# A change to a kernel

A Trainium2 kernel in Tile for eight cores. Each change is traced through the code before it is run; then its result is given, and at the end why.

## The reference

~~~python
import math
import jax, jax.numpy as jnp
from jax import lax
import numpy as np
D_MODEL = 1024
BATCH = 1
SEQ = 512
DEPTH = 2
N_MIXERS = 2
HEAD_DIM = 64
V_DIM = 2 * HEAD_DIM
N_HEADS = D_MODEL // V_DIM
QK_WIDTH = N_HEADS * 2 * HEAD_DIM
V_WIDTH = N_HEADS * V_DIM
ROT_DIM = HEAD_DIM // 4
ROPE_THETA = 500000.0
Q_BLOCK = 128
CONV_WIDTH = 3
CONV_DIM = D_MODEL
D_FF = 4 * D_MODEL
EPS = 1e-6
N_ATTN = (DEPTH + 1) // 2
N_CONV = DEPTH // 2
kernel_name = "hybrid_diffattn_shortconv_sandwich"
def rmsnorm(x, g):
    xf = x.astype(jnp.float32)
    y = xf * lax.rsqrt(jnp.mean(xf * xf, axis=-1, keepdims=True) + EPS)
    return (y * g.astype(jnp.float32)).astype(x.dtype)
def rope_tables(seq_len):
    pos = jnp.arange(seq_len, dtype=jnp.float32)
    inv_freq = ROPE_THETA ** (-jnp.arange(0, ROT_DIM, 2, dtype=jnp.float32) / ROT_DIM)
    ang = pos[:, None] * inv_freq[None, :]
    return jnp.cos(ang), jnp.sin(ang)
def apply_partial_rope(t, cos, sin):
    half = ROT_DIM // 2
    x1 = t[..., :half].astype(jnp.float32)
    x2 = t[..., half:ROT_DIM].astype(jnp.float32)
    c = cos[None, :, None, None, :]
    s = sin[None, :, None, None, :]
    rot = jnp.concatenate([x1 * c - x2 * s, x2 * c + x1 * s], axis=-1).astype(t.dtype)
    return jnp.concatenate([rot, t[..., ROT_DIM:]], axis=-1)
def lambda_init_fn(layer_idx):
    return 0.8 - 0.6 * math.exp(-0.3 * layer_idx)
def diff_attention(x, w_qkv, w_o, lq1, lk1, lq2, lk2, subln_g, lambda_init):
    B, S, _ = x.shape
    qkv = x @ w_qkv
    q = qkv[..., :QK_WIDTH].reshape(B, S, N_HEADS, 2, HEAD_DIM)
    k = qkv[..., QK_WIDTH:2 * QK_WIDTH].reshape(B, S, N_HEADS, 2, HEAD_DIM)
    v = qkv[..., 2 * QK_WIDTH:].reshape(B, S, N_HEADS, V_DIM)
    cos, sin = rope_tables(S)
    q = apply_partial_rope(q, cos, sin) * (HEAD_DIM ** -0.5)
    k = apply_partial_rope(k, cos, sin)
    lam = (jnp.exp(jnp.sum(lq1.astype(jnp.float32) * lk1.astype(jnp.float32)))
           - jnp.exp(jnp.sum(lq2.astype(jnp.float32) * lk2.astype(jnp.float32)))
           + lambda_init)
    n_blocks = S // Q_BLOCK
    qb = q.reshape(B, n_blocks, Q_BLOCK, N_HEADS, 2, HEAD_DIM).transpose(1, 0, 2, 3, 4, 5)
    k32 = k.astype(jnp.float32)
    key_pos = jnp.arange(S)
    def block(args):
        q_i, i = args
        s = jnp.einsum('bqhcd,bkhcd->bhcqk', q_i.astype(jnp.float32), k32)
        q_pos = i * Q_BLOCK + jnp.arange(Q_BLOCK)
        mask = key_pos[None, :] <= q_pos[:, None]
        s = jnp.where(mask, s, -jnp.inf)
        p = jax.nn.softmax(s, axis=-1)
        a = p[:, :, 0] - lam * p[:, :, 1]
        return jnp.einsum('bhqk,bkhe->bqhe', a.astype(v.dtype), v)
    o = lax.map(block, (qb, jnp.arange(n_blocks)))
    o = o.transpose(1, 0, 2, 3, 4).reshape(B, S, N_HEADS, V_DIM)
    o = rmsnorm(o, subln_g) * (1.0 - lambda_init)
    return o.reshape(B, S, V_WIDTH) @ w_o
def short_conv(x, w_in, conv_w, w_out):
    h = x @ w_in
    b_gate = h[..., :CONV_DIM]
    c_gate = h[..., CONV_DIM:2 * CONV_DIM]
    u = c_gate * h[..., 2 * CONV_DIM:]
    up = jnp.pad(u, ((0, 0), (CONV_WIDTH - 1, 0), (0, 0)))
    S = x.shape[1]
    y = (conv_w[0] * up[:, 0:S] + conv_w[1] * up[:, 1:S + 1] + conv_w[2] * up[:, 2:S + 2])
    return (b_gate * y) @ w_out
def sq_relu_mlp(x, w_up, w_down):
    return jnp.square(jax.nn.relu(x @ w_up)) @ w_down
def setup_float32(seed: int = 0) -> dict:
    key = jax.random.key(0)
    ks = jax.random.split(key, 20)
    f32 = jnp.float32
    D = D_MODEL
    def nrm(k, shape, scale):
        return jax.random.normal(k, shape, f32) * scale
    return {
        "x": nrm(ks[0], (BATCH, SEQ, D), 1.0),
        "attn_w_qkv": nrm(ks[1], (N_ATTN, D, 2 * QK_WIDTH + V_WIDTH), D ** -0.5),
        "attn_w_o": nrm(ks[2], (N_ATTN, V_WIDTH, D), V_WIDTH ** -0.5),
        "attn_lambda_q1": nrm(ks[3], (N_ATTN, HEAD_DIM), 0.1),
        "attn_lambda_k1": nrm(ks[4], (N_ATTN, HEAD_DIM), 0.1),
        "attn_lambda_q2": nrm(ks[5], (N_ATTN, HEAD_DIM), 0.1),
        "attn_lambda_k2": nrm(ks[6], (N_ATTN, HEAD_DIM), 0.1),
        "attn_subln_g": 1.0 + nrm(ks[7], (N_ATTN, V_DIM), 0.02),
        "conv_w_in": nrm(ks[8], (N_CONV, D, 3 * CONV_DIM), D ** -0.5),
        "conv_w": nrm(ks[9], (N_CONV, CONV_WIDTH, CONV_DIM), CONV_WIDTH ** -0.5),
        "conv_w_out": nrm(ks[10], (N_CONV, CONV_DIM, D), CONV_DIM ** -0.5),
        "mlp_w_up": nrm(ks[11], (DEPTH, D, D_FF), D ** -0.5),
        "mlp_w_down": nrm(ks[12], (DEPTH, D_FF, D), D_FF ** -0.5),
        "norm_mixer_pre": 1.0 + nrm(ks[13], (DEPTH, D), 0.02),
        "norm_mixer_post": 1.0 + nrm(ks[14], (DEPTH, D), 0.02),
        "norm_mlp_pre": 1.0 + nrm(ks[15], (DEPTH, D), 0.02),
        "norm_mlp_post": 1.0 + nrm(ks[16], (DEPTH, D), 0.02),
    }
def reference_float32(x, attn_w_qkv, attn_w_o, attn_lambda_q1, attn_lambda_k1, attn_lambda_q2,
              attn_lambda_k2, attn_subln_g, conv_w_in, conv_w, conv_w_out, mlp_w_up,
              mlp_w_down, norm_mixer_pre, norm_mixer_post, norm_mlp_pre, norm_mlp_post):
    for i in range(DEPTH):
        h = rmsnorm(x, norm_mixer_pre[i])
        j = i // N_MIXERS
        if i % N_MIXERS == 0:
            m = diff_attention(h, attn_w_qkv[j], attn_w_o[j], attn_lambda_q1[j],
                               attn_lambda_k1[j], attn_lambda_q2[j], attn_lambda_k2[j],
                               attn_subln_g[j], lambda_init_fn(i))
        else:
            m = short_conv(h, conv_w_in[j], conv_w[j], conv_w_out[j])
        x = x + rmsnorm(m, norm_mixer_post[i])
        h = rmsnorm(x, norm_mlp_pre[i])
        x = x + rmsnorm(sq_relu_mlp(h, mlp_w_up[i], mlp_w_down[i]), norm_mlp_post[i])
    return x
_drawn_inputs = setup_float32
def setup_float32(seed=0):
    import zlib
    import numpy as np
    out = dict(_drawn_inputs(seed))
    spreads = {}
    factors = {'attn_lambda_q2': 64.0,
     'attn_subln_g': 7.956,
     'norm_mlp_pre': 2.735,
     'norm_mlp_post': 3.34,
     'norm_mixer_post': 2.91}
    for name, (base, spread) in spreads.items():
        noise = np.random.default_rng([zlib.crc32(name.encode()), seed]).standard_normal(out[name].shape)
        drawn = base * np.exp(spread * noise) if base else spread * noise
        out[name] = __import__('jax').numpy.asarray(drawn.astype(out[name].dtype))
    for name, factor in factors.items():
        out[name] = (out[name] * factor).astype(out[name].dtype)
    return out
def setup_inputs():
    return {k: jnp.asarray(v).astype(jnp.bfloat16) for k, v in setup_float32(0).items()}
def reference(**inputs):
    out = reference_float32(**{k: v.astype(jnp.float32) for k, v in inputs.items()})
    return jax.tree.map(lambda v: v.astype(jnp.bfloat16), out)
~~~

## The kernel

This version passes the check below.

~~~python
import math
import numpy as np
import concourse.bass as bass
from concourse import mybir
D = 1024
SEQ = 512
EPS = 1e-6
LAMBDA_INIT = 0.8 - 0.6 * math.exp(0.0)
ROT = 16
THETA = 500000.0
HEAD_DIM = 64
GROUPS = [list(range(8))]
AF = mybir.ActivationFunctionType
ALU = mybir.AluOpType
BF = mybir.dt.bfloat16
F32 = mybir.dt.float32
AX = mybir.AxisListType
def input_shard_spec():
    every = ("core_a", "core_b", "hbm")
    return {
        "mlp_w_up": (None, None, every),
        "mlp_w_down": (None, every, None),
        "conv_w": (None, None, every),
    }
def _np_bf16():
    import ml_dtypes
    return ml_dtypes.bfloat16
def kernel(tc, ins, outs):
    nc = tc.nc
    out = outs[0]
    ident_np = np.eye(128, dtype=np.float32)
    mask_np = np.where(np.arange(128)[None, :] > np.arange(128)[:, None], -1e30, 0.0)
    sel_np = (np.arange(128)[:, None] % 32 == np.arange(128)[None, :] % 32).astype(np.float32)
    pos = np.arange(SEQ, dtype=np.float32)
    inv = (np.float32(THETA) ** (-np.arange(0, ROT, 2, dtype=np.float32) / ROT)).astype(np.float32)
    ang = (pos[:, None] * inv[None, :]).astype(np.float32)
    cos, sin = np.cos(ang).T, np.sin(ang).T
    ctab, stab = np.ones((128, SEQ), np.float32), np.zeros((128, SEQ), np.float32)
    swap_np = np.zeros((128, 128), np.float32)
    for base in (0, HEAD_DIM):
        ctab[base : base + 8] = ctab[base + 8 : base + 16] = cos
        stab[base : base + 8], stab[base + 8 : base + 16] = -sin, sin
        for e in range(8):
            swap_np[base + e, base + 8 + e] = swap_np[base + 8 + e, base + e] = 1.0
    red_np = np.zeros((128, 2, 32), np.float32)
    for p in range(128):
        for T in range(2):
            red_np[p, T, 16 * T + p % 16] = 1.0
    cb_np = np.concatenate([ident_np, mask_np, swap_np, red_np.reshape(128, 64)], axis=1).astype(_np_bf16())
    ct_np = np.concatenate([ctab, stab], axis=1).astype(_np_bf16())
    cf_np = np.concatenate([sel_np, ident_np], axis=1)
    cb_dram = nc.inline_tensor(cb_np, name="const_bf")
    ct_dram = nc.inline_tensor(ct_np, name="const_rope")
    cf_dram = nc.inline_tensor(cf_np, name="const_f32")
    pid = nc.sync.partition_id()
    ET = mybir.EngineType
    with (
        tc.sbuf_pool(name="w", bufs=1) as wp,
        tc.sbuf_pool(name="work", bufs=2) as sp,
        tc.psum_pool(name="mm", bufs=7) as pmm,
        tc.psum_pool(name="keep", bufs=1) as pkeep,
        tc.manual_schedule(),
    ):
        def const_tile(shape, dt, name):
            return wp.tile(shape, dt, name=name)
        def bank(name, shape=(128, 512), dt=F32):
            return pmm.tile(list(shape), dt, name=name, tag="mm")
        def mm(*args, **kw):
            return nc.tensor.matmul(*args, **kw)
        def follow(d, inst):
            tc.add_manual_dep(
                d.ins, inst.ins.name,
                mybir.DependencyInfo(mybir.DependencyClass.Sync, mybir.DependencyReason.DATA),
                reason="loads keep pace with the work",
            )
        def load(dst, src, after=None):
            d = nc.sync.dma_start(out=dst, in_=src)
            for inst in after or ():
                follow(d, inst)
        mhalf = const_tile([128, 1], F32, "mhalf")
        nc.vector.memset(mhalf[:], -0.5)
        x_rows = ins["x"][0].rearrange("(c s) (q d) -> c q s d", c=2, q=4)
        def load_x(c):
            nc.sync.dma_start(out=xs[c][:], in_=x_rows[c][:, bass.ds(pid * 32, 32)])
        def load_qkv(s, after=None):
            load(
                wqkv[:, :, 128 * s : 128 * s + 128],
                ins["attn_w_qkv"][0].rearrange("(k p) f -> p k f", p=128)[:, :, bass.ds(pid * 128 + 1024 * s, 128)],
                after,
            )
        def load_gain_rows(w, n, eng=nc.sync):
            eng.dma_start(out=grow[w][:], in_=ins[n].rearrange("l (k p) -> (l k) p", p=128))
        xs = [const_tile([128, 256], BF, f"xs{c}") for c in range(2)]
        wqkv = const_tile([128, 8, 384], BF, "wqkv")
        grow = [const_tile([16, 128], BF, f"grow{w}") for w in range(2)]
        cb = const_tile([128, 448], BF, "cb")
        ident, maskb, swap = cb[:, 0:128], cb[:, 128:256], cb[:, 256:384]
        red = cb[:, 384:448].rearrange("p (T m) -> p T m", T=2)
        ct = const_tile([128, 2, SEQ], BF, "ct")
        cf = const_tile([128, 256], F32, "cf")
        sel, identf = cf[:, 0:128], cf[:, 128:256]
        nc.scalar.dma_start(out=cb[:], in_=cb_dram[:, :])
        nc.scalar.dma_start(out=cf[:], in_=cf_dram[:, :])
        load_gain_rows(0, "norm_mixer_pre", nc.scalar)
        warm = const_tile([128, 1], F32, "warm")
        nc.scalar.activation(warm[:], mhalf[:], AF.Exp)
        load_x(0)
        load_qkv(0)
        load_x(1)
        load_qkv(1)
        lamv = const_tile([128, 4, 64], BF, "lamv")
        for i, n in enumerate(("attn_lambda_q1", "attn_lambda_k1", "attn_lambda_q2", "attn_lambda_k2")):
            nc.sync.dma_start(out=lamv[:, i, :], in_=ins[n][0:1, :].broadcast_to([128, 64]))
        subg = const_tile([128, 1], BF, "subg")
        post = {n: const_tile([128, 2, 256], BF, n) for n in ("norm_mixer_post", "norm_mlp_post")}
        wo = const_tile([128, 8, 1024], BF, "wo")
        w_mix = [wo, wo]
        wup = [const_tile([128, 8, 512], BF, f"wup{l}") for l in range(2)]
        wdn = [const_tile([128, 4, 1024], BF, f"wdn{l}") for l in range(2)]
        win = const_tile([128, 8, 384], BF, "win")
        cw = const_tile([128, 3], BF, "cw")
        def post_gains(name):
            src = ins[name][:, :].rearrange("l (q c) -> q l c", q=4)
            for l in range(2):
                yield 0.2, (post[name][:, l, :], src[:, l].unsqueeze(1).broadcast_to([4, 32, 256]))
        def load_rows(t, src):
            n, width = t.shape[1], t.shape[2]
            step = 1024 // width
            for k in range(0, n, step):
                yield 0.78, (t[:, k : k + step], src.rearrange("(k p) f -> p k f", p=128)[:, k : k + step])
        def late_loads():
            rope = ct_dram[:, :].rearrange("p (a b) -> p a b", a=2)
            win_src = ins["conv_w_in"][0].rearrange("(k p) f -> p k f", p=128)
            wdn0 = list(load_rows(wdn[0], ins["mlp_w_down"][0]))
            wup1 = list(load_rows(wup[1], ins["mlp_w_up"][1]))
            wdn1 = list(load_rows(wdn[1], ins["mlp_w_down"][1]))
            wout = list(load_rows(wo, ins["conv_w_out"][0]))
            yield "agx0"
            yield 0.4, (ct[:, :, 0:256], rope[:, :, 0:256])
            yield 0.0, "rope0"
            yield 1.46, (
                wqkv[:, :, 256:384],
                ins["attn_w_qkv"][0].rearrange("(k p) f -> p k f", p=128)[:, :, bass.ds(pid * 128 + 2048, 128)],
            )
            yield 0.0, "v"
            yield "agx1"
            yield 0.4, (ct[:, :, 256:512], rope[:, :, 256:512])
            yield 0.0, "rope1"
            yield 0.08, (subg[:], ins["attn_subln_g"].rearrange("a e -> e a"))
            yield 0.04, (grow[1][:], ins["norm_mlp_pre"].rearrange("l (k p) -> (l k) p", p=128))
            yield 0.0, "gains"
            yield from load_rows(wo, ins["attn_w_o"][0])
            yield from post_gains("norm_mixer_post")
            yield 0.0, "mix0"
            yield "o0"
            yield from load_rows(wup[0], ins["mlp_w_up"][0])
            yield 0.0, "up0"
            yield from wdn0[0:1]
            yield "agm00"
            yield from wdn0[1:4]
            yield 0.0, "down0"
            yield "o1"
            yield from post_gains("norm_mlp_post")
            yield 0.0, "post"
            for s in range(3):
                for h in range(2):
                    yield 0.73, (
                        win[:, 4 * h : 4 * h + 4, 128 * s : 128 * s + 128],
                        win_src[:, 4 * h : 4 * h + 4, bass.ds(pid * 128 + 1024 * s, 128)],
                    )
            yield 0.2, (cw[:], ins["conv_w"][0].rearrange("k p -> p k"))
            yield 0.0, "conv"
            yield "rs0011"
            yield from wout
            yield 0.0, "mix1"
            yield "rb0"
            yield from wup1[0:3]
            yield "agc1"
            yield "y0"
            yield from wup1[3:4]
            yield 0.0, "up1"
            yield from wdn1[0:2]
            yield "rb1"
            yield from wdn1[2:4]
            yield 0.0, "down1"
        ag = [
            [[const_tile([128, 8, 128], BF, f"ag{s}{c}{j}") for j in range(2)] for c in range(2)] for s in range(3)
        ]
        agx = [[const_tile([128, 4, 8, 32], BF, f"agx{c}{j}") for j in range(2)] for c in range(2)]
        rb = [const_tile([128, 8, 32], F32, f"rb{c}") for c in range(2)]
        a2a = [[const_tile([128, 8, 32], BF, f"a2a{s}{c}") for c in range(2)] for s in range(2)]
        rs = [
            [[const_tile([128, 2, 512], BF, f"rs{l}{c}{h}") for h in range(2)] for c in range(2)] for l in range(2)
        ]
        fin = [const_tile([128, 8, 256], BF, f"fin{c}") for c in range(2)]
        shared = [t[:] for grp in (*(a for b in ag for a in b), *agx, rb, *a2a, *(a for b in rs for a in b), fin) for t in grp]
        zeros = const_tile([128, 512], BF, "zeros")
        nc.vector.memset(zeros[:], 0.0)
        keep = pkeep.tile([128, 512], F32, name="keep")
        ones = const_tile([32, 128], F32, "ones")
        nc.vector.memset(ones[:], 1.0)
        u = const_tile([128, 2 + SEQ], BF, "u")
        nc.vector.memset(u[:, 0:2], 0.0)
        gpre = const_tile([128, 2, 2, 8], F32, "gpre")
        lamp = const_tile([128, 2, 64], F32, "lamp")
        lamq = lamv[:].rearrange("p (a b) e -> p a b e", b=2)
        neglam = const_tile([128, 1], F32, "neglam")
        lamdiag = const_tile([128, 128], F32, "lamdiag")
        subg8 = const_tile([128, 1], F32, "subg8")
        cdiag = [const_tile([128, 128], BF, f"cd{k}") for k in range(3)]
        free = {"PE": 0.6, "ACT": 0.0, "DVE": 0.0, "POOL": 0.0, "DMA": 0.0}
        lag = {"PE": 0.2, "ACT": 0.08, "DVE": 0.08, "POOL": 0.08}
        now, end = [0.0], [0.0]
        events = {}
        procs = []
        running = [None]
        def spawn(gen, prio=0.0, wait=0.0, slack=0.0):
            procs.append({"g": gen, "t": max(now[0], end[0]) + wait, "e": None, "p": prio, "s": slack, "n": len(procs)})
        def spend(engine, dur):
            free[engine] = max(free[engine], now[0]) + dur
            end[0] = max(end[0], free[engine] + lag[engine])
        def idle(engine):
            return max(0.0, free[engine] - end[0])
        def then():
            now[0] = end[0]
        def sent(dur):
            free["DMA"] = max(free["DMA"], end[0] + 0.6) + dur
            return free["DMA"] + 0.5
        def mark(name, at=None):
            events[name] = end[0] if at is None else at
        def priority(x, slack=0.0):
            running[0]["p"], running[0]["s"] = x, slack
        def start_of(p):
            t = p["t"] if p["e"] is None else max(p["t"], events.get(p["e"], float("inf")))
            return max(t, free["PE"]) if p["p"] >= 1 else t
        def drive():
            live = list(procs)
            while live:
                p = min(live, key=lambda p: (start_of(p) + p["s"], p["p"], p["n"]))
                at = start_of(p)
                assert at < float("inf"), [p["e"] for p in live]
                while at - free["PE"] > (0.5 if at < 40 else 0.75):
                    mm(keep[:], zeros[:, 0:128], zeros[:], start=True, stop=True)
                    free["PE"] += 0.43 if free["PE"] < 4.5 else 0.27
                known = len(procs)
                now[0] = end[0] = at
                p["e"], running[0] = None, p
                try:
                    r = next(p["g"])
                except StopIteration:
                    live.remove(p)
                else:
                    p["t"] = end[0]
                    if isinstance(r, str):
                        p["t"], p["e"] = now[0], r
                    elif r is not None:
                        p["t"] += r
                live.extend(procs[known:])
        def small(name, n=1):
            return sp.tile([128, n], F32, name=name, bufs=6)
        def power(v, r=None):
            r = small("rstd") if r is None else r
            nc.gpsimd.tensor_tensor(r[:], v, mhalf[:], ALU.pow)
            spend("POOL", 0.51)
            return r
        def square_sum(src, n=256, scale=1.0):
            junk = sp.tile([128, n], BF, name=f"junk{n}", bufs=1 if n > 256 else 2)
            ss = small("ss")
            nc.scalar.activation(junk[:], src, AF.Square, scale=scale, accum_out=ss[:])
            spend("ACT", 0.2 + n * 0.00085)
            return ss
        def same_token(ss):
            ps = bank("pss")
            mm(ps[:, 0:1], sel, ss[:], start=True, stop=True)
            spend("PE", 0.14)
            return ps[:, 0:1]
        def prescale(a, name):
            a2 = const_tile([128, 1], F32, name + "q")
            nc.vector.tensor_scalar(a2[:], a[:], a[:], 1.0 / D, ALU.mult, ALU.mult)
            spend("DVE", 0.13)
            return a, a2
        def cores(ap):
            return ap.rearrange("p (R t) -> p R t", R=8)
        def gathered(slots, q, j):
            return slots[j][:].rearrange("p R (q r) -> p q R r", q=4)[:, q]
        def every(c, q, j):
            return agx[c][j][:, q].rearrange("p R r -> p (R r)")
        KK = [(q, j) for j in range(2) for q in range(4)]
        def transpose_gains(w):
            gp = bank("pg", (128, 512), BF)
            nc.tensor.transpose(gp[:, 0:16], grow[w][:], ident[0:16, 0:16])
            spend("PE", 0.1)
            yield
            nc.vector.tensor_copy(gpre[:, w].rearrange("p b c -> p (b c)"), gp[:, 0:16])
            spend("DVE", 0.1)
        def prepare():
            yield 3.0
            yield from transpose_gains(0)
            mark("gpre")
            yield max(0.0, 7.3 - now[0])
            nc.gpsimd.tensor_tensor(lamp[:], lamq[:, :, 0, :], lamq[:, :, 1, :], ALU.mult)
            lams = const_tile([128, 2], F32, "lams")
            nc.vector.tensor_reduce(lams[:], lamp[:], AX.X, ALU.add)
            spend("POOL", 0.3)
            then()
            spend("DVE", 0.2)
            yield
            lame = const_tile([128, 2], F32, "lame")
            nc.scalar.activation(lame[:], lams[:], AF.Exp)
            spend("ACT", 0.1)
            yield
            nc.vector.scalar_tensor_tensor(
                neglam[:], lame[:, 1:2], -LAMBDA_INIT, lame[:, 0:1], ALU.add, ALU.subtract
            )
            spend("DVE", 0.1)
            yield
            nc.vector.tensor_scalar(lamdiag[:], identf, neglam[:], None, ALU.mult)
            spend("DVE", 0.17)
            mark("lambda")
            yield "loaded gains"
            nc.vector.tensor_scalar(subg8[:], subg[:], 1.0 - LAMBDA_INIT, None, ALU.mult)
            spend("DVE", 0.1)
            mark("subg")
            yield from transpose_gains(1)
        gate = {}
        def launched(name, inst):
            gate[name] = inst
            mark("sent " + name)
        def loader():
            after, done = [], 0.0
            for item in late_loads():
                if isinstance(item, str):
                    yield "sent " + item
                    after.append(gate[item])
                    free["DMA"] = max(free["DMA"], now[0] + 1.3)
                elif isinstance(item[1], str):
                    mark("loaded " + item[1], done + 0.95)
                else:
                    load(*item[1], after)
                    after = []
                    free["DMA"] += item[0]
                    done = free["DMA"]
        def prepare_conv():
            yield "agm01"
            yield "loaded conv"
            cwf = const_tile([128, 3], F32, "cwf")
            nc.vector.tensor_copy(cwf[:], cw[:])
            for k in range(3):
                nc.vector.tensor_scalar(cdiag[k][:], ident, cwf[:, k : k + 1], None, ALU.mult)
            spend("DVE", 0.6)
        def prepare_x(c, at):
            yield at
            ss = square_sum(xs[c][:])
            yield
            ps = same_token(ss)
            yield
            v = small("var")
            nc.vector.tensor_scalar(v[:], ps, 1.0 / D, EPS, ALU.mult, ALU.add)
            spend("DVE", 0.07)
            yield
            r = power(v[:])
            yield
            xn = sp.tile([128, 256], BF, name="xb")
            nc.vector.tensor_scalar(xn[:], xs[c][:], r[:], None, ALU.mult)
            spend("DVE", 0.2)
            yield
            yield "gpre"
            yield from send_rows(xn, 0, 0, agx[c], f"agx{c}")
        qkT = const_tile([128, 2, SEQ], BF, "qkT")
        qT, kT = qkT[:, 0, :], qkT[:, 1, :]
        vs = [const_tile([128, 2, 128], BF, f"v{c}") for c in range(2)]
        o_send = [const_tile([128, 8, 32], BF, f"osend{c}") for c in range(2)]
        y_send = [const_tile([128, 8, 32], BF, f"ysend{c}") for c in range(2)]
        def qkv(c):
            tok = slice(256 * c, 256 * c + 256)
            yield f"agx{c}"
            if c == 1:
                yield "rope01"
            qk = sp.tile([128, 512], BF, name="qk")
            def evacuate(s, ps):
                cols = slice(256 * s, 256 * s + 256)
                nc.scalar.activation(qk[:, cols], ps[:, 0:256], AF.Copy, scale=HEAD_DIM ** -0.5 if s == 0 else 1.0)
                spend("ACT", 0.27)
                mark(f"qk{c}{s}")
                yield
                yield f"loaded rope{c}"
                if c == 1:
                    yield "dg1"
                pr = bank("pr")
                mm(pr[:, 0:256], swap, qk[:, cols], start=True, stop=True)
                t1 = sp.tile([128, 256], BF, name="t1")
                t2 = sp.tile([128, 256], BF, name="t2")
                nc.vector.tensor_tensor(t1[:], qk[:, cols], ct[:, 0, tok], ALU.mult)
                spend("PE", 0.13)
                spend("DVE", 0.2)
                yield
                nc.vector.tensor_tensor(t2[:], pr[:, 0:256], ct[:, 1, tok], ALU.mult)
                spend("DVE", 0.34)
                yield
                nc.vector.tensor_tensor(qkT[:, s, tok], t1[:], t2[:], ALU.add)
                spend("DVE", 0.2)
                mark(f"rope{c}{s}")
            for s in range(2):
                ps = bank("pqk")
                yield max(0.0, 6.0 + 1.5 * s - now[0])
                for n, (q, j) in enumerate(KK):
                    mm(
                        ps[:, 0:256], wqkv[:, 2 * q + j, 128 * s : 128 * s + 128], every(c, q, j),
                        start=n == 0, stop=n == 7,
                    )
                    if n % 2 == 1:
                        spend("PE", 0.263)
                        if n < 7:
                            yield -0.2
                spawn(evacuate(s, ps))
                yield -0.2
        def values(c):
            yield f"qk{c}1"
            yield "loaded v"
            yield max(0.0, 10.0 - now[0])
            pv = bank("pv")
            for T in range(2):
                for n, (q, j) in enumerate(KK):
                    mm(
                        pv[:, 128 * T : 128 * T + 128],
                        every(c, q, j)[:, 128 * T : 128 * T + 128], wqkv[:, 2 * q + j, 256:384],
                        start=n == 0, stop=n == 7,
                    )
                    if n % 4 == 3:
                        spend("PE", 0.263)
                        yield -0.2
            yield 0.2
            if c == 0:
                nc.scalar.activation(vs[c][:].rearrange("p a b -> p (a b)"), pv[:, 0:256], AF.Copy)
                spend("ACT", 0.26)
            else:
                nc.vector.tensor_copy(vs[c][:].rearrange("p a b -> p (a b)"), pv[:, 0:256])
                spend("DVE", 0.34)
            mark(f"v{c}")
        def attend(i):
            n = 128 * (i + 1)
            yield f"rope{i // 2}0"
            yield f"rope{i // 2}1"
            if i >= 2:
                yield "pt0"
                yield "pt1"
            s, nm = (sp.tile([128, 2], F32, name=x, bufs=4) for x in ("s", "nm"))
            sc = [bank("sc0"), bank("sc1")]
            for c in range(2):
                lo = 64 * c
                mm(
                    sc[c][:, 0:n], qT[lo : lo + 64, 128 * i : 128 * i + 128], kT[lo : lo + 64, 0:n],
                    start=True, stop=False, skip_group_check=True,
                )
            for c in range(2):
                mm(sc[c][:, 128 * i : n], ident, maskb, start=False, stop=True, skip_group_check=True)
            spend("PE", 0.12 + n * 0.0014)
            yield
            for c in range(2):
                if i >= 2:
                    yield idle("DVE")
                nc.vector.tensor_reduce(nm[:, c : c + 1], sc[c][:, 0:n], AX.X, ALU.max, negate=True)
                spend("DVE", 0.07 + n * 0.00104)
            yield
            p = sp.tile([128, 2, 512], BF, name="p")
            for c in range(2):
                if i >= 2:
                    yield idle("ACT")
                nc.scalar.activation(
                    p[:, c, 0:n], sc[c][:, 0:n], AF.Exp, bias=nm[:, c : c + 1], scale=1.0,
                    accum_out=s[:, c : c + 1],
                )
                spend("ACT", 0.24 + n * 0.00083)
            yield "lambda"
            yield
            dg = sp.tile([128, 128], BF, name="dg")
            if i == 3:
                yield "mix00 scaled"
            if i == 2:
                yield "sent agm00"
            r2 = small("r2")
            nc.vector.reciprocal(r2[:], s[:, 1:2])
            nc.vector.tensor_scalar(dg[:], lamdiag[:], s[:, 0:1], r2[:], ALU.mult, ALU.mult)
            po = bank("po")
            nc.vector.tensor_scalar(po[:, 128:129], s[:, 0:1], math.sqrt(128 * EPS), None, ALU.mult)
            spend("DVE", 0.45)
            mark(f"dg{i}")
            yield
            at = bank("at")
            for j in range(i + 1):
                blk = slice(128 * j, 128 * j + 128)
                mm(at[:, blk], p[:, 0, blk], ident, start=True, stop=False, skip_group_check=True)
                mm(at[:, blk], p[:, 1, blk], dg[:], start=False, stop=True, skip_group_check=True)
            spend("PE", 0.13 * (i + 1))
            yield
            if i >= 2:
                yield idle("ACT")
            ab = sp.tile([128, 512], BF, name="ab")
            nc.scalar.activation(ab[:, 0:n], at[:, 0:n], AF.Copy)
            spend("ACT", 0.05 + n * 0.00083)
            yield
            yield f"v{i // 2}"
            for j in range(i + 1):
                mm(
                    po[:, 0:128], ab[:, 128 * j : 128 * j + 128], vs[j // 2][:, j % 2, :], start=j == 0, stop=j == i
                )
            spend("PE", 0.07 * (i + 1))
            yield
            ss = square_sum(po[:, 0:129], 129, 128 ** -0.5)
            mark(f"ss{i}")
            yield
            f = power(ss[:])
            yield
            on = sp.tile([128, 128], BF, name="on")
            nc.scalar.activation(on[:], po[:, 0:128], AF.Copy, scale=f[:])
            spend("ACT", 0.26)
            yield
            pt = bank("pt", (128, 512), BF)
            nc.tensor.transpose(pt[:, 0:128], on[:], ident)
            spend("PE", 0.07)
            mark(f"pt{i}")
            yield
            yield "subg"
            o_made[i // 2] = nc.vector.tensor_scalar(
                o_send[i // 2][:, 4 * (i % 2) : 4 * (i % 2) + 4, :], pt[:, 0:128].rearrange("p (S t) -> p S t", S=4),
                subg8[:], None, ALU.mult,
            )
            spend("DVE", 0.2)
            mark(f"att{i}")
        o_made = [None] * 4
        resid, pre_b = [xs[0][:], xs[1][:]], [None, None]
        with tc.collective(replica_groups=GROUPS, shared_outs=shared, sems=40) as cc:
            sems = iter(cc.sems)
            def send_rows(xb, which, l, slots, name):
                ps = bank("psend", (128, 2, 4, 32), BF)
                for j in range(2):
                    nc.tensor.transpose(
                        ps[:, j].rearrange("p q r -> p (q r)"), xb[:, 128 * j : 128 * j + 128], ident
                    )
                spend("PE", 0.13)
                yield
                for j in range(2):
                    ht = sp.tile([128, 4, 32], BF, name=f"ht{j}")
                    g = gpre[:, which, l].rearrange("p (q j) -> p q j", j=2)[:, :, j]
                    last = nc.vector.tensor_tensor(
                        ht[:], ps[:, j], g.unsqueeze(2).broadcast_to([128, 4, 32]), ALU.mult
                    )
                    sm = next(sems)
                    if len(slots[j].shape) == 4:
                        inc = cc.remote_dma_broadcast_einops(
                            slots[j][:], ht[:], remote_sem=sm, repeat="R p q r -> S p q R r"
                        )
                    else:
                        inc = cc.remote_dma_broadcast_einops(
                            slots[j][:], ht[:].rearrange("p a b -> p (a b)"), remote_sem=sm, repeat="R p f -> S p R f"
                        )
                    cc.wait_inc(sm, inc, acquire=[slots[j][:]])
                    spend("DVE", 0.2)
                    sent(0.73)
                mark(name, free["DMA"] - 0.1)
                launched(name, last)
            def a2a_send(s, c, src, name, inst):
                sm = next(sems)
                inc = cc.remote_dma_broadcast_einops(
                    a2a[s][c][:], src[:], remote_sem=sm, rearrange="R p S f -> S p R f"
                )
                cc.wait_inc(sm, inc, acquire=[a2a[s][c][:]])
                mark(name, sent(0.19))
                launched(name, inst)
            def send_scale(col, slot, name):
                dia = sp.tile([32, 32], F32, name="bl")
                nc.vector.tensor_scalar(dia[:], identf[0:32, 0:32], col, None, ALU.mult)
                spend("DVE", 0.1)
                yield
                ps = bank("pscale")
                mm(ps[:, 0:32], ones[:], dia[:], start=True, stop=True)
                spend("PE", 0.14)
                yield
                row = sp.tile([128, 32], F32, name="brow")
                inst = nc.vector.tensor_copy(row[:], ps[:, 0:32])
                spend("DVE", 0.1)
                yield
                sm = next(sems)
                inc = cc.remote_dma_broadcast_einops(slot[:], row[:], remote_sem=sm, repeat="R p f -> S p R f")
                cc.wait_inc(sm, inc, acquire=[slot[:]])
                mark(name, sent(0.37))
                launched(name, inst)
            def residual(m, g, c, pre, res, name=""):
                ss = square_sum(m)
                yield
                ps = same_token(ss)
                mg = sp.tile([128, 256], F32, name="mg")
                if pre is None:
                    nc.vector.tensor_tensor(mg[:], m, g, ALU.mult)
                else:
                    nc.vector.scalar_tensor_tensor(mg[:], m, pre[0][:], g, ALU.mult, ALU.mult)
                spend("DVE", 0.37)
                yield
                v = small("var")
                nc.vector.tensor_scalar(v[:], ps, 1.0 / D if pre is None else pre[1][:], EPS, ALU.mult, ALU.add)
                spend("DVE", 0.13)
                mark(name + " scaled")
                yield
                f = power(v[:])
                yield
                xb = sp.tile([128, 256], BF, name="xb")
                nc.vector.scalar_tensor_tensor(xb[:], mg[:], f[:], resid[c], ALU.mult, ALU.add)
                spend("DVE", 0.4)
                res.extend([xb, mg, f])
                yield
            def after(l, c, kind, mg, f, old):
                x1 = const_tile([128, 256], F32, f"x{kind}{l}{c}")
                nc.vector.scalar_tensor_tensor(x1[:], mg[:], f[:], old, ALU.mult, ALU.add)
                spend("DVE", 0.4)
                resid[c] = x1[:]
                yield
                ss = square_sum(x1[:])
                yield
                ps = same_token(ss)
                yield
                if (kind, c) == ("mlp", 1):
                    yield "mix10 scaled"
                v = small("var")
                nc.vector.tensor_scalar(v[:], ps, 1.0 / D, EPS, ALU.mult, ALU.add)
                iv = const_tile([128, 1], F32, f"iv{kind}{l}{c}")
                nc.vector.reciprocal(iv[:], v[:])
                spend("DVE", 0.2)
                if kind == "mix":
                    pre_b[c] = prescale(iv, f"iv{kind}{l}{c}")
                else:
                    yield
                    r = power(v[:], const_tile([128, 1], F32, f"rc{c}"))
                    yield from send_scale(iv[0:32], rb[c], f"rb{c}")
                    pre_b[c] = prescale(r, f"rc{c}")
            def mix_out(l, c):
                yield f"loaded mix{l}"
                w = w_mix[l]
                ps = bank("pmix")
                for r in range(8):
                    for q in range(4):
                        mm(
                            ps[32 * q : 32 * q + 32, 0:256], a2a[l][c][:, r, :], w[:, r, 256 * q : 256 * q + 256],
                            start=r == 0, stop=r == 7, tile_position=(0, 32 * q), skip_group_check=True,
                        )
                spend("PE", 1.16)
                if (l, c) == (0, 1):
                    mark("wo free")
                yield
                res = []
                yield from residual(ps[:, 0:256], post["norm_mixer_post"][:, l], c, None if l == 0 else pre_b[c], res, f"mix{l}{c}")
                yield from send_rows(res[0], 1, l, ag[2 * l][c], f"agm{l}{c}")
                spawn(after(l, c, "mix", res[1], res[2], resid[c]), 0.5, 5.0)
            def mlp(l, c):
                yield f"loaded up{l}"
                src = ag[2 * l][c]
                act = sp.tile([128, 4, 256], BF, name="act")
                def square(h, ps):
                    rl = sp.tile([128, 512], F32, name="rl")
                    nc.scalar.activation(rl[:], ps[:], AF.Relu)
                    spend("ACT", 0.48)
                    yield
                    for m in range(2):
                        nc.vector.tensor_tensor(
                            act[:, 2 * h + m, :].rearrange("p (T S t) -> p S T t", T=2, S=8),
                            ps[:, 256 * m : 256 * m + 256].rearrange("p (S T t) -> p S T t", T=2, S=8),
                            rl[:, 256 * m : 256 * m + 256].rearrange("p (S T t) -> p S T t", T=2, S=8), ALU.mult,
                        )
                    spend("DVE", 0.7)
                    mark(f"act{l}{c}{h}")
                for h in range(2):
                    ps = bank("pup")
                    for m in range(2):
                        for n, (q, j) in enumerate(KK):
                            mm(
                                cores(ps[:, 256 * m : 256 * m + 256]),
                                wup[l][:, 2 * q + j, 256 * h + 128 * m : 256 * h + 128 * m + 128],
                                gathered(src, q, j), start=n == 0, stop=n == 7,
                            )
                            if n == 3:
                                spend("PE", 0.525)
                                yield -0.2
                        spend("PE", 0.525)
                        if m == 0:
                            yield -0.2
                    spawn(square(h, ps))
                    yield -0.2
                part = sp.tile([128, 2, 1024], BF, name="part")
                tiles_apart = c == 1
                pd = {}
                for h, T in ((0, 0), (0, 1), (1, 0), (1, 1)):
                    n = 256 if tiles_apart and (h, T) == (1, 1) else 512
                    pd[h, T] = [(bank(f"pd{h}{T}"), 512 * h + lo, n) for lo in range(0, 512, n)]
                def evacuate(h, T):
                    for k, (ps, lo, n) in enumerate(pd[h, T]):
                        dst = part[:, T, lo : lo + n]
                        if (h, T, k) != (1, 1, 0):
                            inst = nc.scalar.activation(dst, ps[:, 0:n], AF.Copy)
                            spend("ACT", 0.05 + n * 0.00084)
                        else:
                            inst = nc.vector.tensor_copy(dst, ps[:, 0:n])
                            spend("DVE", 0.07 + n * 0.00104)
                    mark(f"part{l}{c}{h}{T}")
                    if T == 0 and not tiles_apart:
                        return
                    yield
                    if not tiles_apart:
                        yield f"part{l}{c}{h}0"
                    sm = next(sems)
                    if tiles_apart:
                        dst = rs[l][c][h][:, T]
                        inc = cc.remote_dma_broadcast_einops(
                            dst, part[:, T, 512 * h : 512 * h + 512], remote_sem=sm,
                            rearrange="R (S t) c -> S (R t) c", sizes={"S": 8},
                        )
                    else:
                        dst = rs[l][c][h][:]
                        inc = cc.remote_dma_broadcast_einops(
                            dst, part[:, :, 512 * h : 512 * h + 512], remote_sem=sm,
                            rearrange="R (S t) T c -> S (R t) T c", sizes={"S": 8},
                        )
                    cc.wait_inc(sm, inc, acquire=[dst])
                    arrival = sent(0.37 if tiles_apart else 0.73)
                    if not tiles_apart:
                        mark(f"rs{l}{c}{h}0", arrival)
                    mark(f"rs{l}{c}{h}{T}", arrival)
                    launched(f"rs{l}{c}{h}{T}", inst)
                for half in range(2):
                    yield f"act{l}{c}{half}"
                    yield f"loaded down{l}"
                    for h in range(2):
                        for T in range(2):
                            for ps, lo, n in pd[h, T]:
                                for m in (2 * half, 2 * half + 1):
                                    mm(
                                        ps[:, 0:n], act[:, m, 128 * T : 128 * T + 128],
                                        wdn[l][:, m, lo : lo + n], start=m == 0, stop=m == 3,
                                    )
                            spend("PE", 0.53)
                            if half == 1:
                                spawn(evacuate(h, T), -1.0)
                                if (h, T) == (1, 1):
                                    priority(0.0)
                                    mark(f"dense{l}{c}")
                            yield -0.2
            def mlp_sum(l, c, res):
                yield "loaded post"
                ps = bank("psum")
                for h in range(2):
                    for T in range(2):
                        yield f"rs{l}{c}{h}{T}" if (h, T) == (1, 1) else f"rs{l}{c}10"
                        for q in (2 * h, 2 * h + 1):
                            mm(
                                ps[32 * q : 32 * q + 32, 0:256], red[:, T, :],
                                rs[l][c][h][:, T, 256 * (q % 2) : 256 * (q % 2) + 256],
                                start=T == 0, stop=T == 1, tile_position=(0, 32 * q), skip_group_check=True,
                            )
                        spend("PE", 0.19)
                yield
                yield from residual(ps[:, 0:256], post["norm_mlp_post"][:, l], c, pre_b[c], res)
            def conv(c):
                yield "loaded conv"
                ps = [bank("pc0"), bank("pc1")]
                dst = {1: ps[0][:, 0:256], 2: ps[0][:, 256:512], 0: ps[1][:, 0:256]}
                bg = sp.tile([128, 256], F32, name="bg")
                def gate_u():
                    yield f"rb{c}"
                    cg = sp.tile([128, 256], F32, name="cg")
                    nc.vector.tensor_tensor(cores(cg[:]), cores(dst[1]), rb[c][:], ALU.mult)
                    spend("DVE", 0.34)
                    yield
                    nc.vector.tensor_tensor(u[:, 2 + 256 * c : 258 + 256 * c], dst[2], cg[:], ALU.mult)
                    spend("DVE", 0.34)
                    mark(f"conv{c}")
                def gate_b():
                    yield
                    nc.scalar.activation(bg[:], dst[0], AF.Copy)
                    spend("ACT", 0.26)
                for s in (1, 2, 0):
                    for n, (q, j) in enumerate(KK):
                        mm(
                            cores(dst[s]), win[:, 2 * q + j, 128 * s : 128 * s + 128], gathered(ag[1][c], q, j),
                            start=n == 0, stop=n == 7,
                        )
                        if n % 2 == 1:
                            spend("PE", 0.263)
                            if (s, n) == (2, 7):
                                spawn(gate_u(), -0.5)
                            if (s, n) == (0, 7):
                                spawn(gate_b(), -0.5)
                            yield -0.2
                priority(0.0)
                yield f"conv{c}"
                taps = bank("taps")
                for k in range(3):
                    mm(taps[:, 0:256], cdiag[k][:], u[:, 256 * c + k : 256 * c + k + 256], start=k == 0, stop=k == 2)
                spend("PE", 0.4)
                yield
                inst = nc.vector.tensor_tensor(
                    y_send[c][:].rearrange("p S t -> p (S t)"), taps[:, 0:256], bg[:], ALU.mult
                )
                spend("DVE", 0.34)
                a2a_send(1, c, y_send[c], f"y{c}", inst)
                yield f"y{c}"
            def finish(c, xb):
                dst = out[0, 256 * c : 256 * c + 256].rearrange("(R t) (q c) -> q t R c", R=8, q=4)
                parts = 1 + 3 * c
                for h in range(parts):
                    half = slice(128 // parts * h, 128 // parts * (h + 1))
                    sm = next(sems)
                    inc = cc.remote_dma_broadcast_einops(
                        fin[c][half], xb[half, :], remote_sem=sm, repeat="R p f -> S p R f"
                    )
                    cc.wait_inc(sm, inc, acquire=[fin[c][half]])
                if c == 0:
                    yield "sent rs1111"
                for q in range(4):
                    eng = nc.sync if q % 2 == 0 or c == 0 else nc.scalar
                    d = eng.dma_start(out=dst[q], in_=fin[c][32 * q : 32 * q + 32])
                    if (c, q) == (0, 0):
                        follow(d, gate["rs1111"])
            def chunk(c):
                yield f"att{2 * c}"
                yield f"att{2 * c + 1}"
                a2a_send(0, c, o_send[c], f"o{c}", o_made[c])
                yield f"o{c}"
                yield from mix_out(0, c)
                heavy = 1.0 + 0.1 * c
                priority(heavy)
                yield f"agm0{c}"
                yield from mlp(0, c)
                res = []
                yield from mlp_sum(0, c, res)
                yield from send_rows(res[0], 0, 1, ag[1][c], f"agc{c}")
                spawn(after(0, c, "mlp", res[1], res[2], resid[c]), 0.5)
                if c == 1:
                    yield "conv0"
                priority(heavy + 0.5, 0.3)
                yield f"agc{c}"
                yield from conv(c)
                yield from mix_out(1, c)
                if c == 1:
                    yield "dense10"
                priority(heavy + 1, 0.3 if c == 0 else 0.0)
                yield f"agm1{c}"
                yield from mlp(1, c)
                res = []
                yield from mlp_sum(1, c, res)
                yield from finish(c, res[0])
            spawn(prepare())
            for c, at in enumerate((3.5, 5.4)):
                spawn(prepare_x(c, at), 0.01 * c)
            spawn(prepare_conv(), 0.6)
            spawn(loader())
            for c in range(2):
                spawn(qkv(c), 1.0 + 0.1 * c)
                spawn(values(c), 1.01 + 0.1 * c)
                for i in (2 * c, 2 * c + 1):
                    spawn(attend(i), 0.1 * (i ^ 1))
            for c in range(2):
                spawn(chunk(c), 0.05 * c)
            drive()
~~~

## The check

Each version is built for the chip and then run in the instruction-level simulator with its race detector on. The run must end, and the outputs must be finite and agree with the reference within bounds. A version can fail by a data race, a semaphore race, a deadlock, NaN or inf, wrong values, a read of memory that it has not written, or a refusal by the build. The simulator fills memory that was never written with NaN and refuses most reads of bytes that still belong to an earlier tile. Tile gives a tile its slot at its first write; tiles of one tag take their slots in the order in which the code first writes them, while other ready work may be reordered; a deadlock over slots is found when the kernel is built. The race detector takes semaphore waits and drains, with what follows from them, as order. Queue order serves between TensorE's matmuls and transposes, except in the row-tile case below; on another engine it does not order a compute instruction's write after an earlier compute instruction's read, whatever the distance. It also counts as data races, when nothing orders them, two engines on one PSUM bank and 32-partition quadrant, reads included; two matmuls from different row tiles of one tiling mode into one bank and quadrant; and two Pool instructions in which different Q7 cores both read or both write the same 16 partitions, the cores being counted from each operand's start partition. A wait on an engine's compute instruction covers its earlier compute instructions. Most reads of SBUF or PSUM bytes last written under another tensor's name are refused, padding included.

## Change 1, to the kernel above

~~~diff
--- before.py
+++ after.py
@@ -556,8 +556,11 @@
                         )
                     cc.wait_inc(sm, inc, acquire=[slots[j][:]])
                     spend("DVE", 0.2)
-                    sent(0.73)
+                    arrival = sent(0.73)
+                    if j == 0:
+                        mark(name + " half", arrival - 0.15)
                 mark(name, free["DMA"] - 0.1)
+                mark(name + " all", arrival - 0.15)
                 launched(name, last)
             def a2a_send(s, c, src, name, inst):
                 sm = next(sems)
@@ -652,7 +655,7 @@
                 spawn(after(l, c, "mix", res[1], res[2], resid[c]), 0.5, 5.0)
             def mlp(l, c):
                 yield f"loaded up{l}"
-                src = ag[2 * l][c]
+                src, got = ag[2 * l][c], f"agm{l}{c}"
                 act = sp.tile([128, 4, 256], BF, name="act")
                 def square(h, ps):
                     rl = sp.tile([128, 512], F32, name="rl")
@@ -669,18 +672,19 @@
                     mark(f"act{l}{c}{h}")
                 for h in range(2):
                     ps = bank("pup")
-                    for m in range(2):
-                        for n, (q, j) in enumerate(KK):
+                    order = [(m, j) for j in range(2) for m in range(2)]
+                    for step, (m, j) in enumerate(order if h == 0 else sorted(order)):
+                        if h == 0 and j == 1:
+                            yield f"{got} all"
+                        for q in range(4):
                             mm(
                                 cores(ps[:, 256 * m : 256 * m + 256]),
                                 wup[l][:, 2 * q + j, 256 * h + 128 * m : 256 * h + 128 * m + 128],
-                                gathered(src, q, j), start=n == 0, stop=n == 7,
+                                gathered(src, q, j), start=(q, j) == (0, 0) and (h, m) != (0, 1), stop=(q, j) == (3, 1),
+                                skip_group_check=True,
                             )
-                            if n == 3:
-                                spend("PE", 0.525)
-                                yield -0.2
                         spend("PE", 0.525)
-                        if m == 0:
+                        if step < 3:
                             yield -0.2
                     spawn(square(h, ps))
                     yield -0.2
@@ -826,7 +830,7 @@
                 yield from mix_out(0, c)
                 heavy = 1.0 + 0.1 * c
                 priority(heavy)
-                yield f"agm0{c}"
+                yield f"agm0{c} half"
                 yield from mlp(0, c)
                 res = []
                 yield from mlp_sum(0, c, res)
@@ -841,7 +845,7 @@
                 if c == 1:
                     yield "dense10"
                 priority(heavy + 1, 0.3 if c == 0 else 0.0)
-                yield f"agm1{c}"
+                yield f"agm1{c} half"
                 yield from mlp(1, c)
                 res = []
                 yield from mlp_sum(1, c, res)
~~~

### Trace

1. Hunks, in order.
- `send_rows`: `arrival = sent(0.73)`. Two new marks follow, `name + " half"` after the j=0 send and `name + " all"` after both. Only the driver's Python timing is touched; no semaphore or buffer changes.
- `mlp`: `got = f"agm{l}{c}"`, a string naming the event.
- Up projection: matmul order, `start`, `stop`, `skip_group_check`, the yields and a new wait on `"{got} all"`. It touches the `pup` bank (tag "mm", 7 slots), `wup[l]` and `ag[2*l][c][j]`.
- `chunk`, twice: `agm0{c}` and `agm1{c}` become the ` half` events.

2. Are the new event names always marked before they are needed? `send_rows(res[0], 1, l, ag[2 * l][c], f"agm{l}{c}")` marks "agm00 half" at j=0 and "agm00 all" after the loop, with no `yield` inside the loop. Both are therefore in `events` when `mix_out` returns to `chunk`. The assertion `at < float("inf")` cannot trip on them. For agx and agc the extra marks have no reader. "agm01", which `prepare_conv` awaits, is still marked by `mark(name, free["DMA"] - 0.1)`. `arrival` is bound on both trips.

3. Does the old end of `mlp` need a removed name? The loop variable `n` is gone from the up part, but `n = 256 if tiles_apart ...` rebinds it before use. `square` and `evacuate` take `ps` as an argument or from `pd`, and loop over their own `m` or `k`. Nothing dangles.

4. Run h=0 by hand. `order` = [(0,0),(1,0),(0,1),(1,1)] as (m, j).
- Step 0, m=0, j=0: q=0 has `(q, j) == (0, 0) and (h, m) != (0, 1)` true, so start=True on columns 0:256; q=1..3 accumulate.
- Step 1, m=1, j=0: start=False on all four, columns 256:512.
- Step 2, m=0, j=1: four more, stop at q=3.
- Step 3, m=1, j=1: four more, stop at q=3.
Each half of the bank gets eight terms, each (q, j) once, with weight row block `2 * q + j` and `gathered(src, q, j)`, as before.

5. Suspicion: m=1 never has start=True, so could it add onto stale data from the bank's former tile? The Trainium skill's page on PSUM says that a `first_mm` matmul clears the written-bits of the whole 2 KiB bank over the quadrants it writes, and that a later matmul without it overwrites where the bit is clear. `bank("pup")` is 512 fp32, exactly one bank. The weight slice has 128 columns, so all four quadrants are written. Step 0's first matmul clears columns 256:512 too, and step 0 itself sets bits only on columns 0:256. Step 1 at q=0 overwrites, and q=1 onward adds. The stale bits are dealt with.

6. What if m=1 kept its own start? That would wipe m=0's bits midway and lose the j=0 half. The exclusion `(h, m) != (0, 1)` prevents exactly this: in h=0 only one start is issued, ahead of everything else in that bank. Queue order on TensorE keeps it first, since matmuls start and complete in program order.

7. Run h=1. `sorted(order)` = [(0,0),(0,1),(1,0),(1,1)]. m=0: start at (0,0), stop at (3,1), eight terms. m=1: start=True at (0,0), since (1,1) is not (0,1). This clears the bits of the whole bank, including m=0's, but m=0 is already complete and bits, not data, are cleared. No further matmul lands on columns 0:256. Values survive, as they did in the former order.

8. Could another process put a matmul into this bank between steps 0 and 3? The driver may interleave others at each `yield -0.2`, but their tiles hold other slots, and `keep` is in another pool. The readers of `pup` come from `spawn(square(h, ps))`, issued after step 3, so no early release occurs and no ACT or DVE access overlaps an unfinished write in emission order.

9. Is slot 1's data guarded, now that the stage starts at "half"? The event times are only estimates; real guards are `cc.wait_inc(sm, inc, acquire=[slots[j][:]])`, one semaphore and one tile per j. Steps 0 and 1 read only `ag[..][0]`; steps 2 and 3 are the first readers of `ag[..][1]`, whose acquire was already issued before `chunk` resumed. The two sends write separate tiles, so reading slot 0 while slot 1 arrives shares no bytes. How the acquire places its wait is not printed, but the former order also read j=0 slots before j=1 slots in separate tiles.

10. Could the earlier start close a cycle between cores? PE stalling on slot 0 or 1 needs every core's `ht0` and `ht1`. Both are DVE products of two transposes that precede the mlp matmuls in every PE stream, and the DVE pair is emitted without a yield between. No send waits on a later matmul.

11. Does the emission order shift enough to strand a bank slot? With D1 and D2 = D1 + 0.73 the DMA times, the old start was D2 − 0.1; half is D1 + 0.5 − 0.15 = D2 − 0.38. The stage begins at most about 0.28 earlier in the model. "all" is D2 + 0.35, that is 0.73 after half, while steps 0 and 1 spend 1.05. So the new wait usually adds no pause, and `pup` is held for about as long as before. The most demanding moment is c=1, where `pd` has five banks; they are first written after `act{l}{c}0`, unchanged. The full slot history cannot be formed by hand, so a small risk remains.

12. `wo` is reloaded for `conv_w_out` behind "rs0011", and `mix_out(0, 1)` must be emitted earlier. mlp(0,0) still spends about 8.4 of PE time, and its launch moves by roughly 0.28. Attend 2 and 3 continue from "sent agm00" and "mix00 scaled", so `mix_out(0, 1)` should lie some microseconds ahead of the reload. That margin looks ample.

13. Operands: `cores(ps[...])` is [128, 8, 32] and matches `gathered`; the stationary is [128, 128]; 256 columns fit one bank. `skip_group_check` is already a keyword used in `attend`, and it covers the m=1 group opening without a start.

14. Weighing: no fault found. The riskiest new access is m=1's first matmul without start in h=0, closed by m=0's `start=(q, j) == (0, 0) and (h, m) != (0, 1)` clearing the whole bank first. The remaining doubt is a slot cycle from the shifted emission order. The forecast is a pass.

Verdict before the run: it passes the check (chance of passing: 87 in 100).

### Result

The version passed the check.

## Why change 1 passed

A near version gave wrong values:

~~~text
AssertionError: relative error 4.224060e-01 > 2e-2
assert 0.4224059596053727 < 0.02
~~~

From that version to this one:

~~~diff
--- before.py
+++ after.py
@@ -681,5 +681,5 @@
                                 cores(ps[:, 256 * m : 256 * m + 256]),
                                 wup[l][:, 2 * q + j, 256 * h + 128 * m : 256 * h + 128 * m + 128],
-                                gathered(src, q, j), start=(q, j) == (0, 0), stop=(q, j) == (3, 1),
+                                gathered(src, q, j), start=(q, j) == (0, 0) and (h, m) != (0, 1), stop=(q, j) == (3, 1),
                                 skip_group_check=True,
                             )
~~~

The version could most easily have broken in the first `pup` bank, where the h=0 `order` interleaves two accumulation groups: m=0 on columns 0:256 and m=1 on columns 256:512, visited as (0,0), (1,0), (0,1), (1,1).

The deciding rule is from the Trainium skill's PSUM page. A matmul with `start` clears the written-bits, not the data, of the whole 2 KiB bank over the quadrants it writes; a matmul without it overwrites where the bit is clear and adds where it is set.

`start=(q, j) == (0, 0) and (h, m) != (0, 1)` leaves one start in h=0, ahead of all else in that bank. It clears the right half too, so the first m=1 matmul overwrites and the rest add, while the m=0 bits stay set for its j=1 terms.

The near version lacks only `and (h, m) != (0, 1)`. There the m=1 start clears the m=0 bits between its j=0 and j=1 steps, and the first m=0 matmul of j=1 overwrites the sum. Half of the eight terms are lost, with no bank error, only `relative error 4.224060e-01 > 2e-2`. The message names no matmul, but the two versions differ only in this expression.

For h=1, `sorted(order)` finishes m=0 before the m=1 start, so that start clears bits nobody uses again.

The trace in hindsight. Steps 5 and 6 decided it: one start clears both halves, and a second start between the j steps would drop the j=0 sums of m=0. The near version's wrong values bear out step 6. Recounted: half falls 0.28 before the old mark (D2 − 0.38 against D2 − 0.1), "all" comes 0.73 after half, steps 0 and 1 spend 1.05, and `mlp(0, 0)` spends 4.2 + 4.24 = 8.44 of PE time.

Step 9 left open how `acquire` works: `cc.wait_inc` holds no engine itself, and this core's later reads and writes of the slot named in `acquire=` wait for the announced count, so each j has its own guard. Step 11 left the slot history uncounted and step 12 estimated a margin; the pass closes both doubts for this build and simulator run. Nothing here was run on a chip.

To carry over. When a change interleaves two accumulation groups in one PSUM bank and quadrant, check that only the first matmul issued there starts, and that no other start falls between a group's first and last matmul.
